# Transformer block: latent attention, sparse attention, gated mixing and product-key experts

A Trainium2 kernel in raw Bass, and a series of changes to it. Each change is traced through the code, then its result is given.

The kernel takes 512 tokens in `NT` = 4 tiles of 128 rows through the stages listed in `STAGES`, from index scores over both attentions, the output projections and the norm to the expert picks. PE, ACT and DVE walk the same list of units, interleaved with rounds of eight expert rows. SP loads each tile's queries into `qg` and `qb_t` and streams weights through the four slots of `ring`, while Pool gathers expert rows into `ub` and `vbuf` by indirect DMA. PE writes eight PSUM banks of 512 fp32 columns, which ACT and DVE empty into SBUF. Nothing orders the engines except counted semaphores, so each reuse of a bank, slot or view rests on a wait for an exact count.

## The inputs

The reference program's inputs, by name, type and shape:

~~~text
x: float32 [1, 512, 1024]
positions: int32 [1, 512]
w_in: float32 [1024, 4328]
b_in: float32 [4328]
mla_q_norm: float32 [768]
mla_kv_norm: float32 [256]
w_q_up: float32 [768, 768]
w_kv_up: float32 [256, 1024]
w_o_mla: float32 [512, 1024]
w_o_dsa: float32 [512, 1024]
rel_bias: float32 [32, 8]
w_out: float32 [1024, 1024]
ln1_g: float32 [1024]
ln1_b: float32 [1024]
w_peer_q: float32 [1024, 2048]
peer_sub_keys: float32 [8, 2, 128, 128]
peer_u: float32 [16384, 1024]
peer_v: float32 [16384, 1024]
ln2_g: float32 [1024]
ln2_b: float32 [1024]
~~~

## The kernel

This version passes the check below. Parts that the changes do not touch are left out, as marked.

~~~python
from contextlib import ExitStack
import numpy as np
import concourse.bass as bass
from concourse import mybir
F32 = mybir.dt.float32
BF16 = mybir.dt.bfloat16
I32 = mybir.dt.int32
U32 = mybir.dt.uint32
ALU = mybir.AluOpType
ACT = mybir.ActivationFunctionType
AX = mybir.AxisListType.X
P = 128
D = 1024
S = 512
KD = D // P
NT = S // P
H = 8
NOPE, ROPE, MV = 64, 32, 64
QR, KVR = 768, 256
HD = 64
TOPK = min(256, S // 4)
CHUNK = 64
NEXP_SIDE = 128
NPK = 16
SLOTS = H * NPK
MLA_SCALE = (NOPE + ROPE) ** -0.5
ALPHA = 2.0 ** 0.25
LN_EPS, RMS_EPS = 1e-5, 1e-6
NEG = -1.0e30
TAKEN = -3.0e38
GQ = 16
NG = P // GQ
NS = 32
QB_ = P // NS
STEPS = [(-10 ** 6, 15), (-90, 14), (-63, 13), (-45, 12), (-31, 11), (-22, 10), (-15, 9), (-11, 8), (-7, 7),
         (-6, 6), (-5, 5), (-4, 4), (-3, 3), (-2, 2), (-1, 1), (0, 0), (1, 17), (2, 18), (3, 19), (4, 20),
         (5, 21), (6, 22), (7, 23), (8, 24), (12, 25), (16, 26), (23, 27), (32, 28), (46, 29), (64, 30), (91, 31)]
C_KV, C_KR, C_QB = QR, QR + KVR, QR + KVR + ROPE
C_KB = C_QB + H * HD
C_QI = C_KB + 2 * HD
C_KI = C_QI + H * HD
C_GATE = C_KI + HD + H
FEATURES = ([[(C_KR, ROPE)] * 4, [(C_KB, P)], [(C_KI, HD + H)]]
# ... lines 44 to 47 left out
NF = len(FEATURES)
T_KR, T_KB, T_KI, T_C, T_QB, T_QI = 0, 1, 2, 3, 11, 15
C_ORDER = [4, 5, 6, 7, 0, 1, 2, 3]
LOADS = [(0, 3), (3, 4), (7, 4), (11, 4), (15, 4)]
WIDTH = [sum(w for _, w in f) for f in FEATURES]
RING_W = 1024 + NEXP_SIDE
CHUNKS = 32
CH = 8
OWN = (3, 7)
THEIRS = [k for k in range(CH) if k not in OWN]
CP, CV = len(THEIRS), len(OWN)
UR = 4
IR = 4
NR = SLOTS // CH
STAGES = [("index", 5, 1.8), ("mla", 10, 3.0), ("start", 1, 4.0), ("dsa", 12, 5.0), ("w_o", 10, 1.9),
          ("mix", 8, 1.8), ("norm", 1, 7.0), ("query", 21, 2.2), ("pairs", 9, 2.0), ("pick", 3, 5.0)]
FIRST_SLOT, SPAN = 0, 114
# ... lines 65 to 78 left out
UNITS_AHEAD, UNITS = spread()
# ... lines 80 to 110 left out
    def __init__(self, sem):
        self.sem, self.base, self.n = sem, 0, 0
    def then(self, ins, k=1):
        self.n += k
        ins.then_inc(self.sem, k)
    def now(self):
        return self.base + self.n
def build(nc, xT, x, positions, w_front, w_gate, cf, cb, bcol, bgate, gqcol, gkvcol, wq, wkv, wo, wout, wpq,
          rel_bias, ln, peer_u, peer_v, out):
    d_q = nc.dram_tensor("d_q", (NT, NOPE + ROPE, H * P), F32, kind="Internal").ap()
    d_qb = nc.dram_tensor("d_qb", (NT, HD, P * H), F32, kind="Internal").ap()
    d_qi = nc.dram_tensor("d_qi", (NT, HD, H * P), F32, kind="Internal").ap()
    d_gate = nc.dram_tensor("d_gate", (NT, P, 2 * D), F32, kind="Internal").ap()
    with ExitStack() as ctx:
        def sem(name):
            return ctx.enter_context(nc.semaphore(name))
        def on(stack, name, shape, dt=F32):
            return stack.enter_context(nc.sbuf_tensor(name, shape, dt))
# ... lines 129 to 144 left out
        V = on(keys, "V", [P, NT, H * MV])
# ... lines 146 to 178 left out
        qi_t = qg[0:HD, D:2 * D].rearrange("p (h n) -> p h n", h=H)
        gate_t = qg[:].rearrange("p (a n) -> p a n", a=2)
        qb_t = on(p2, "qb_t", [HD, P, H])
        x_t = on(p2, "x_t", [P, D])
        far = on(p2, "far", [P, S], BF16)
        drop = on(p2, "drop", [P, S], BF16)
        relu = on(p2, "relu", [P, 2, S])
        score = on(p2, "score", [P, S])
        m8 = on(p2, "m8", [P, 8])
        step = on(p2, "step", [P, 2, QB_, S], BF16)
        probs = on(p2, "probs", [P, 4, S])
        prob, probT = probs[:, 0:2, :], probs[:, 2:4, :]
        nmax = on(p2, "nmax", [P, 2, H])
        rsum = on(p2, "rsum", [P, 2, H])
        rinv = on(p2, "rinv", [P, 2, H])
        o_a = on(p2, "o_a", [P, H * MV])
        o_b = on(p2, "o_b", [P, NG // 2, HD])
        oaT = on(p2, "oaT", [P, 4, P])
        obT = on(p2, "obT", [P, 4, P])
        ring = on(p2, "ring", [P, 4, RING_W])
        mg = y
        mg2 = relu[:, 0, :]
        mT = on(p2, "mT", [P, KD, P])
        x1T = mT
        qp = on(p2, "qp", [P, 2, P])
        qpT = on(p2, "qpT", [P, 2, P])
        sk = probs[:].rearrange("p a b -> p (a b)").rearrange("p (j n) -> p j n", n=NEXP_SIDE)
        sk2 = on(p2, "sk2", [P, NEXP_SIDE])
        cand = step[:].rearrange("p a b c -> p (a b c)").bitcast(F32).rearrange("p (h n) -> p h n", h=H)
        cand2 = on(p2, "cand2", [P, NPK * NPK])
        v16 = on(p2, "v16", [P, 2 * H, NPK])
        i16 = on(p2, "i16", [P, 2 * H, NPK], U32)
        i16f = on(p2, "i16f", [P, 2 * H, NPK])
        top = on(p2, "top", [P, H, NPK])
        pick = on(p2, "pick", [P, H, NPK], U32)
        pab = on(p2, "pab", [P, 2, SLOTS], U32)
        pabf = on(p2, "pabf", [P, 2, SLOTS])
# ... lines 216 to 219 left out
        vbuf = on(p2, "vbuf", [P, CH, D])
        idxs = on(p2, "idxs", [P, IR, CH], I32)
        dots = on(p2, "dots", [P, CH])
        ga = on(p2, "ga", [P, 4, CH])
        wgt = on(p2, "wgt", [P, 2, CH])
        diag = on(p2, "diag", [P, CP, P])
        acc = on(p2, "acc", [P, D])
        p2.close()
        keys.close()
        bank = [ctx.enter_context(nc.psum_tensor(f"bank{i}", [P, 512], F32)) for i in range(8)]
# ... lines 230 to 247 left out
        NLOAD = len(LOADS) + 4
# ... lines 249 to 251 left out
        def emptied(eng, t):
            if t in by_dve:
                eng.wait_ge(z["dve_feat"], by_dve.index(t) + 1)
            if t in by_act:
                eng.wait_ge(z["act_feat"], by_act.index(t) + 1)
        @block.sync
        def _(sp):
# ... lines 259 to 278 left out
            load_w(1)
            sp.dma_start(posi[:], positions[0:1, :].to_broadcast([P, S])).then_inc(z["pos_in"], 16)
            with nc.allow_non_contiguous_dma(reason="a few hundred positions"):
                sp.dma_start(posci[:], positions[0, :].rearrange("(t p) -> p t", p=P)).then_inc(z["pos_in"], 16)
# ... lines 283 to 285 left out
            sp.dma_start(wkv_s[:], wkv).then_inc(z["wq_in"], 16)
            sp.dma_start(bgs, bgate[0:1, :].to_broadcast([P, 2 * D])).then_inc(z["bg_in"], 16)
            for n in range(2, len(LOADS)):
                load_w(n)
            sp.wait_ge(z["dve_feat"], by_dve.index(T_QB + 3) + 1)
            for t in range(NT):
                sp.dma_start(d_qb[t], stage_b[:, t * P:t * P + P, :].rearrange("p a b -> p (a b)")).then_inc(z["q_out"], 16)
# ... lines 293 to 314 left out
            for k in range(4):
                sp.dma_start(lnp[:, k, :], ln[k:k + 1, :].to_broadcast([P, D])).then_inc(z["lnp_in"], 16)
            def rows_out(t):
                sp.wait_ge(z["dve_ln"], t + 1)
                sp.dma_start(out[0, t * P:t * P + P, :], y[:]).then_inc(z["out_done"], 16)
            for t in range(NT):
                if t:
                    sp.wait_ge(z["dve_mg"], 2 * t)
                    sp.wait_ge(z["pe_lgb"], NG * t)
                sp.dma_start(qg[0:HD, D:2 * D], d_qi[t]).then_inc(z["q_in"], 16)
                sp.dma_start(qg[0:NOPE + ROPE, 0:D], d_q[t]).then_inc(z["q_in"], 16)
                sp.dma_start(qb_t[:].rearrange("p n h -> p (n h)"), d_qb[t]).then_inc(z["q_in"], 16)
                for c in range(CHUNKS):
# ... lines 328 to 335 left out
                    if t or c >= 4:
                        mt, mc = divmod(CHUNKS * t + c - 4, CHUNKS)
                        if mc < 8:
                            sp.wait_ge(z["pe_wo"], 8 * mt + mc + 1)
                        elif mc < 16:
                            sp.wait_ge(z["pe_mix"], 8 * mt + mc - 7)
                        else:
                            sp.wait_ge(z["pe_sk"], 16 * mt + mc - 15)
                    src = wo[:, c, :] if c < 8 else wout[:, c - 8, :] if c < 16 else wpq[:, c - 16, :]
                    sp.dma_start(ring[:, c % 4, 0:1024 if c < 16 else RING_W], src).then_inc(ring_in[c % 4], 16)
            for t in range(NT - 2, NT):
                rows_out(t)
            sp.wait_ge(z["out_done"], 16 * NT)
        @block.gpsimd
        def _(pool):
            regs = [pool.alloc_register(n) for n in ("next_t", "next_r", "next_u", "next_p", "next_v")]
            next_t, next_r, next_u, next_p, next_v = regs
            for r in (next_t, next_r):
                pool.reg_mov(r, 1)
            for r in (next_u, next_p, next_v):
                pool.reg_mov(r, 2)
            def turn(name, count):
                pool.wait_ge(z[name], pool.snap(count))
                pool.reg_add(count, count, 1)
            def rounds(first, start):
                for e in range(IR):
                    pool.tensor_copy(idxs[:, e, :], eidx[:].rearrange("p t s -> p (t s)")[:, bass.ds(first * CH + e * CH, CH)]).then_inc(z["pool_idx"], 1)
                    turn("pool_idx", next_r)
                    for k in range(CH):
                        turn("dve_dot", next_u)
                        pool.indirect_dma_start(out=ub[:, k % UR, :], out_offset=None, in_=peer_u[:, :],
                                                in_offset=bass.IndirectOffsetOnAxis(ap=idxs[:, e, k:k + 1], axis=0)).then_inc(u_in[k % UR], 16)
                        if not (start and e == 0):
                            row_v((e - 1) % IR, k)
            def row_v(e, k, last=False):
                if last:
                    n = (NT * NR - 1) * (CV if k in OWN else CP) + (OWN if k in OWN else THEIRS).index(k)
                    pool.wait_ge(z["dve_acc" if k in OWN else "pe_acc"], n + 2)
                elif k in OWN:
                    turn("dve_acc", next_v)
                else:
                    turn("pe_acc", next_p)
                pool.indirect_dma_start(out=vbuf[:, k, :], out_offset=None, in_=peer_v[:, :],
                                        in_offset=bass.IndirectOffsetOnAxis(ap=idxs[:, e, k:k + 1], axis=0)).then_inc(v_in[k], 16)
            turn("dve_sel", next_t)
            rounds(0, True)
            with pool.Fori(1, NR // IR) as four:
                rounds(four * IR, False)
            with pool.Fori(1, NT) as t:
                turn("dve_sel", next_t)
                with pool.Fori(0, NR // IR) as four:
                    rounds(t * NR + four * IR, False)
            for k in range(CH):
                row_v(IR - 1, k, last=True)
        @block.tensor
        def _(pe):
            loaded = {}
            def w_ready(n):
                if n not in loaded:
                    loaded[n] = True
                    pe.wait_ge(w_in_s[n % 2], 16 * (n // 2 + 1))
            def mm(o, a, b, first, last, **kw):
                return pe.matmul(o, a, b, start=first, stop=last, **kw)
            pe.wait_ge(z["kc_in"], 32)
            pe.wait_ge(z["xT_in"], 64)
            ssq = {}
            def sum_squares(c):
                j = len(ssq)
                ssq[c] = j
                pe.wait_ge(z["act_sq"], j + 1)
                isq = C_ORDER[j] < 6
                same = [i for i in range(8) if (C_ORDER[i] < 6) == isq]
                mm(bank[4 if isq else 5][:], kf[:, K_ONE:K_ONE + P], sq[:, j % 2, :], j == same[0], j == same[-1]).then_inc(z["pe_ssq"], 1)
            for n, (a, cnt) in enumerate(LOADS):
                w_ready(n)
                off = 0
                width = sum(WIDTH[a:a + cnt])
                for t in range(a, a + cnt):
# ... lines 414 to 416 left out
                    for k in range(KD):
                        ins = mm(bank[t % 4][0:w, :], wring[:, n % 2, k * width + off:k * width + off + w], xT_s[:, k, :], k == 0, k == KD - 1)
                    ins.then_inc(z["pe_feat"], 1)
                    off += w
# ... lines 421 to 428 left out
            pe.wait_ge(z["pos_in"], 64)
            mm(bank[7][:, 0:H], kf[0:32, K_D4:K_D4 + P], relb[:], True, True).then_inc(z["pe_bias"], 1)
            pe.wait_ge(z["dve_pos"], 1)
            mm(bank[7][:, 128:256], kf[0:QB_, K_E4:K_E4 + P], posqf[:], True, True).then_inc(z["pe_bias"], 1)
            emptied(pe, 0)
            emptied(pe, NF - 4)
            mm(bank[(NF - 4) % 4][:], kf[:, K_ROT:K_ROT + P], tmp[:, 0, :], True, True).then_inc(z["pe_rot"], 1)
            pe.wait_ge(z["wq_in"], 32)
            pe.wait_ge(z["dve_rn"], 2)
            UB = [(NF - 3) % 4, (NF - 2) % 4, (NF - 1) % 4]
# ... lines 439 to 448 left out
            for j in range(2):
                pe.wait_ge(z["dve_up"], 5 + j)
                mm(bank[4 + j][:], kf[:, K_ROT:K_ROT + P], tmp[:, 2 + j, :], True, True).then_inc(z["pe_rot"], 1)
            for j in range(4):
                b = bank[UB[j % 3]]
# ... lines 454 to 482 left out
            def dot(t, h):
                m = H * t + h
                if m >= 2:
                    pe.wait_ge(z["act_relu"], m - 1)
                mm(bank[2 + h % 2][:], qi_t[:, h, :], kiT[:], True, True).then_inc(z["pe_dot"], 1)
            def mla_logits(t, h):
                n = H * t + h
                if n >= 2:
                    pe.wait_ge(z["act_p"], n - 1)
                mm(bank[h % 2][:], q_t[:, h, :], kT[:, h, :], True, False)
                mm(bank[h % 2][:], kb[:, 0:P], far[:], False, True).then_inc(z["pe_lg"], 1)
            def turn(src, o, k):
                for j in range(4):
                    ins = pe.transpose(o[:, j * P:j * P + P], src[:, k, j * P:j * P + P], ident)
                return ins
            def index(t, i):
                if i == 0:
                    pe.wait_ge(z["q_in"], 16 * 3 * (t + 1))
                    if t:
                        pe.wait_ge(z["act_qpT"], 16 * t)
                        pe.wait_ge(z["act_sk"], 16 * t)
                    else:
                        pe.wait_ge(z["act_v"], NT)
                        pe.wait_ge(z["dve_gate"], 16)
                if i < H // 2:
                    dot(t, 2 * i)
                    dot(t, 2 * i + 1)
                else:
                    pe.wait_ge(z["dve_far"], t + 1)
                    mla_logits(t, 0)
# ... lines 513 to 529 left out
            def dsa_logits(t, i):
                n = NG * t + i
                b = bank[i % 2]
                if i < 2:
                    pe.wait_ge(z["act_p"], H * (t + 1))
                else:
                    pe.wait_ge(z["act_pb"], n - 1)
                mm(b[:], qb_t[:, GQ * i:GQ * i + GQ, :].rearrange("p q h -> p (q h)"), kbT[:], True, False, skip_group_check=True)
                pe.wait_ge(z["dve_step"], n + 1)
                for g in range(QB_):
                    for part in range(3):
                        mm(b[32 * g:32 * g + 32, :], bias_w[:, part, :], step[:, i % 2, g, :], False, False, skip_group_check=True)
                pe.wait_ge(z["dve_drop"], t + 1)
                mm(b[:], kb[:, P * (1 + i):P * (2 + i)], drop[:], False, True, skip_group_check=True).then_inc(z["pe_lgb"], 1)
            def dsa(t, i):
                if i == 0:
                    pe.wait_ge(z["dve_oa"], t + 1)
                    for j in range(4):
                        ins = pe.transpose(bank[5][:, j * P:j * P + P], o_a[:, j * P:j * P + P], ident)
                    ins.then_inc(z["pe_oaT"], 1)
                    dsa_logits(t, 0)
                    pe.wait_ge(z["act_pT"], H * (t + 1))
                if 1 <= i <= NG:
                    j = i - 1
                    pe.wait_ge(z["act_pb"], NG * t + j + 1)
                    if j >= 2:
                        pe.wait_ge(z["act_pTb"], NG * t + j - 1)
                    turn(prob, bank[2 + j % 2], j % 2).then_inc(z["pe_pTb"], 1)
                if 2 <= i <= NG + 1:
                    j = i - 2
                    pe.wait_ge(z["act_pTb"], NG * t + j + 1)
                    if j == 4:
                        pe.wait_ge(z["act_oaT"], t + 1)
                    for k in range(4):
                        ins = mm(bank[4 + j // 4][:, j % 4 * HD:j % 4 * HD + HD], probT[:, j % 2, k * P:k * P + P], vb[:, k, :], k == 0, k == 3)
                    ins.then_inc(z["pe_pvb"], 1)
                if i in (7, 11):
                    j = i // 4 - 1
                    pe.wait_ge(z["dve_ob"], 2 * t + j + 1)
                    if j:
                        pe.wait_ge(z["act_obT"], 4 * t + 2)
                    for q in range(4):
                        ins = pe.transpose(bank[4][0:HD, q * P:q * P + P], o_b[:, q, :], ident)
                    ins.then_inc(z["pe_obT"], 1)
                if i + 1 < NG:
                    dsa_logits(t, i + 1)
            def ring_wait(t, c):
                pe.wait_ge(ring_in[c % 4], 16 * (CHUNKS // 4 * t + c // 4 + 1))
            def w_o(t, c):
                if c == 0:
                    pe.wait_ge(z["act_obT"], 4 * (t + 1))
                    pe.wait_ge(z["act_pb"], NG * (t + 1))
                    pe.wait_ge(z["act_pTb"], NG * (t + 1))
                if c < 8:
                    half, br, quarter = c // 4, (c // 2) % 2, c % 2
                    ring_wait(t, c)
                    o = bank[2 * half + br][:, quarter * 256:quarter * 256 + 256]
                    src = obT if br else oaT
                    for k in range(4):
                        ins = mm(o, src[:, k, :], ring[:, c % 4, k * 256:k * 256 + 256], k == 0, k == 3)
                    ins.then_inc(z["pe_wo"], 1)
                if c == 7:
                    merged_turn(t, 0)
                if c == 9:
                    merged_turn(t, 1)
            def merged_turn(t, j):
                pe.wait_ge(z["dve_mg"], 2 * t + j + 1)
                for k in range(4):
                    ins = pe.transpose(bank[4 + j][:, k * P:k * P + P], mg[:, (4 * j + k) * P:(4 * j + k + 1) * P], ident)
                ins.then_inc(z["pe_mT"], 1)
            def mix(t, c):
                if c == 0:
                    pe.wait_ge(z["act_mT"], 2 * (t + 1))
                ring_wait(t, 8 + c)
                for k in range(KD):
                    ins = mm(bank[c // 4][:, (c % 4) * P:(c % 4) * P + P], mT[:, k, :], ring[:, c % 4, k * P:k * P + P], k == 0, k == KD - 1)
                ins.then_inc(z["pe_mix"], 1)
            def x1_turn(t):
                pe.wait_ge(z["dve_x1"], t + 1)
                for j in range(2):
                    for k in range(4):
                        ins = pe.transpose(bank[2 + j][:, k * P:k * P + P], x1[:, t % 2, (4 * j + k) * P:(4 * j + k + 1) * P], ident)
                    ins.then_inc(z["pe_x1T"], 1)
            def peer_query(t, j):
                n = 16 * t + j
                if j >= 2:
                    pe.wait_ge(z["act_qp"], n - 1)
                else:
                    pe.wait_ge(z["act_x1T"], 2 * (t + 1))
                ring_wait(t, 16 + j)
                for k in range(KD):
                    ins = mm(bank[j % 2][:, 0:P], x1T[:, k, :], ring[:, j % 4, k * P:k * P + P], k == 0, k == KD - 1)
                ins.then_inc(z["pe_qp"], 1)
            def peer_scores(t, j):
                n = 16 * t + j
                if j < 16:
                    pe.wait_ge(z["act_qp"], n + 1)
                    if j >= 2:
                        pe.wait_ge(z["act_qpT"], n - 1)
                    pe.transpose(bank[2 + j % 2][:, 0:P], qp[:, j % 2, :], ident).then_inc(z["pe_qpT"], 1)
                    if j + 2 < 16:
                        peer_query(t, j + 2)
                if 1 <= j <= 16:
                    pe.wait_ge(z["act_qpT"], n)
                    if j >= 3:
                        pe.wait_ge(z["act_sk"], n - 2)
                    mm(bank[4 + (j - 1) % 2][:, 0:P], qpT[:, (j - 1) % 2, :], ring[:, (j - 1) % 4, 1024:RING_W], True, True).then_inc(z["pe_sk"], 1)
            def query(t, i):
                if i == 0:
                    x1_turn(t)
                elif i == 1:
                    peer_query(t, 0)
                    peer_query(t, 1)
                else:
                    peer_scores(t, i - 2)
            stages = dict(index=index, mla=mla, dsa=dsa, w_o=w_o, mix=mix, query=query)
            def unit(t, stage, i):
                if stage in stages:
                    stages[stage](t, i)
            for u in UNITS_AHEAD:
                unit(*u)
            pe.nop().then_inc(z["pe_acc"], CP + 1)
            for r in range(NT * NR):
                for k in range(CH):
                    if k in THEIRS:
                        n = THEIRS.index(k)
                        first, last = r % NR == 0 and n == 0, r % NR == NR - 1 and n == CP - 1
                        pe.wait_ge(z["act_diag"], r * CP + n + 1)
                        pe.wait_ge(v_in[k], r * 16 + 16)
                        if first and r:
                            pe.wait_ge(z["dve_pre"], r // NR)
                        for j in range(2):
                            ins = mm(bank[6 + j][:], diag[:, n, :], vbuf[:, k, j * 512:j * 512 + 512], first, last)
                        ins.then_inc(z["pe_acc"], 1)
                    for u in UNITS.get(r * CH + k, []):
                        unit(*u)
        @block.scalar
        def _(act):
# ... lines 668 to 688 left out
            for j in range(4):
                act.wait_ge(z["pe_up"], 7 + j)
                UB = [(NF - 3) % 4, (NF - 2) % 4, (NF - 1) % 4]
                for e in range(2):
                    ins = act.activation(kT[0:NOPE, 2 * j + e, :], bank[UB[j % 3]][HD * e:HD * e + HD, :], ACT.Copy)
                ins.then_inc(z["act_up"], 1)
            for t in range(NT):
                act.wait_ge(z["pe_up"], 11 + t)
                act.activation(V[:, t, :], bank[UB[(t + 1) % 3]][:], ACT.Copy).then_inc(z["act_v"], 1)
            for n in range(16):
                act.wait_ge(z["dve_gate"], n + 1)
                if n >= 2:
                    act.wait_ge(gate_dma[n % 2], 16 * (n // 2))
                act.activation(gsig[:, n % 2, :], gsum[:, n % 2, :], ACT.Sigmoid).then_inc(z["act_gate"], 1)
            for i in range(2):
                act.wait_ge(gate_dma[i], 16 * 8)
            act.wait_ge(z["q_out"], 16 * 12)
            def index(t, i):
                if i == 0 and t:
                    act.wait_ge(z["dve_mg"], 2 * t)
                if i < H // 2:
                    for h in (2 * i, 2 * i + 1):
                        m = H * t + h
                        act.wait_ge(z["pe_dot"], m + 1)
                        if m >= 2:
                            act.wait_ge(z["dve_ixa"], m - 1)
                        act.activation(relu[:, h % 2, :], bank[2 + h % 2][:], ACT.Relu, scale=HD ** -0.5).then_inc(z["act_relu"], 1)
            def mla(t, i):
                if 1 <= i <= H:
                    h = i - 1
                    act.wait_ge(z["pe_pT"], H * t + h + 1)
                    if h >= 2:
                        act.wait_ge(z["pe_pv"], H * t + h - 1)
                    elif t:
                        act.wait_ge(z["pe_pvb"], NG * t)
                    act.activation(probT[:, h % 2, :], bank[2 + h % 2][:], ACT.Copy).then_inc(z["act_pT"], 1)
                if i < H:
                    act.wait_ge(z["dve_nm"], H * t + i + 1)
                    if i >= 2:
                        act.wait_ge(z["pe_pT"], H * t + i - 1)
                    elif t:
                        act.wait_ge(z["pe_pTb"], NG * t)
                        act.wait_ge(z["dve_cand"], t)
                    act.activation(prob[:, i % 2, :], bank[i % 2][:], ACT.Exp, bias=nmax[:, 0, i:i + 1], accum_out=rsum[:, 0, i:i + 1]).then_inc(z["act_p"], 1)
            def turned(t, j):
                act.wait_ge(z["pe_obT"], 2 * t + j + 1)
                for e in range(2):
                    src = bank[4][0:HD, :].rearrange("p (q k two) -> p two k q", two=2, k=4)[:, e, :, :]
                    act.activation(obT[HD * e:HD * e + HD, :, 64 * j:64 * j + 64], src, ACT.Copy).then_inc(z["act_obT"], 1)
            def dsa(t, i):
                if i == 0:
                    act.wait_ge(z["pe_oaT"], t + 1)
                    if t:
                        act.wait_ge(z["pe_wo"], 8 * t)
                    act.activation(oaT[:].rearrange("p k n -> p (k n)"), bank[5][:], ACT.Copy).then_inc(z["act_oaT"], 1)
                if i == NG:
                    turned(t, 0)
                if 1 <= i <= NG:
                    j = i - 1
                    act.wait_ge(z["pe_pTb"], NG * t + j + 1)
                    if j >= 2:
                        act.wait_ge(z["pe_pvb"], NG * t + j - 1)
                    else:
                        act.wait_ge(z["pe_pv"], H * (t + 1))
                    act.activation(probT[:, j % 2, :], bank[2 + j % 2][:], ACT.Copy).then_inc(z["act_pTb"], 1)
                if i < NG:
                    act.wait_ge(z["dve_nmb"], NG * t + i + 1)
                    if i >= 2:
                        act.wait_ge(z["pe_pTb"], NG * t + i - 1)
                    else:
                        act.wait_ge(z["pe_pT"], H * (t + 1))
                    act.activation(prob[:, i % 2, :], bank[i % 2][:], ACT.Exp, bias=nmax[:, 1, i:i + 1], accum_out=rsum[:, 1, i:i + 1]).then_inc(z["act_pb"], 1)
                if i == NG + 3:
                    turned(t, 1)
            def merged(t, j):
                act.wait_ge(z["pe_mT"], 2 * t + j + 1)
                if t:
                    act.wait_ge(z["pe_qp"], 16 * t)
                act.activation(mT[:, 4 * j:4 * j + 4, :].rearrange("p k n -> p (k n)"), bank[4 + j][:], ACT.Copy).then_inc(z["act_mT"], 1)
            norms = [0]
            def deviations(junk):
                norms[0] += 1
                act.wait_ge(z["dve_mean"], norms[0])
                act.activation(junk, y[:], ACT.Square, bias=lst[:, 3:4], accum_out=lst[:, 4:5]).then_inc(z["act_var"], 1)
                act.wait_ge(z["dve_rv"], norms[0])
                act.activation(lst[:, 6:7], lst[:, 5:6], ACT.Sqrt).then_inc(z["act_std"], 1)
            def x1_turned(t, j):
                act.wait_ge(z["pe_x1T"], 2 * t + j + 1)
                act.activation(x1T[:, 4 * j:4 * j + 4, :].rearrange("p k n -> p (k n)"), bank[2 + j][:], ACT.Copy).then_inc(z["act_x1T"], 1)
# ... lines 778 to 792 left out
            def w_o(t, c):
                if c == 7:
                    merged(t, 0)
                if c == 9:
                    merged(t, 1)
            def first_norm(t, i):
                act.wait_ge(z["pe_mix"], 8 * (t + 1))
                deviations(mT[:].rearrange("p k n -> p (k n)"))
            def query(t, i):
                if i == 0:
                    x1_turned(t, 0)
                    x1_turned(t, 1)
                elif i >= 2:
                    peer_scores(t, i - 2)
            def pairs(t, i):
                if i == H:
                    act.wait_ge(z["dve_top"], t + 1)
                    act.activation(eab[:, 0, :], eab[:, 0, :], ACT.Exp).then_inc(z["act_e"], 1)
            stages = dict(index=index, mla=mla, dsa=dsa, w_o=w_o, norm=first_norm, query=query, pairs=pairs)
            def unit(t, stage, i):
                if stage in stages:
                    stages[stage](t, i)
            for u in UNITS_AHEAD:
                unit(*u)
            for r in range(NT * NR):
# ... lines 818 to 820 left out
                for n, k in enumerate(THEIRS):
                    if r:
                        act.wait_ge(z["pe_acc"], (r - 1) * CP + n + 1 + CP + 1)
                    act.activation(diag[:, n, :], kf[:, K_ID:K_ID + P], ACT.Copy, scale=wgt[:, r % 2, k:k + 1]).then_inc(z["act_diag"], 1)
                if r and r % NR == 0:
# ... lines 826 to 831 left out
        def _(dve):
            own = Signal(z["dve0"])
            def link(ins):
                own.then(ins)
                dve.wait_ge(own.sem, own.now())
            told = {}
            def chained(ins, name, at=None):
                told[name] = told.get(name, 0) + 1
                ins.then_inc(z[name], 1)
                dve.wait_ge(z[name], told[name] if at is None else at)
            TS, TT, STT = dve.tensor_scalar, dve.tensor_tensor, dve.scalar_tensor_tensor
            dve.wait_ge(z["kc_in"], 32)
# ... lines 844 to 850 left out
            MAGIC, TWO_PI = 12582912.0, 6.283185307179586
# ... lines 852 to 854 left out
            PI_LO = 3.14159250
# ... lines 856 to 875 left out
            def latent(j):
                t, c = T_C + j, C_ORDER[j]
                dve.wait_ge(z["act_sq"], j + 1)
                chained(TS(lat[:, c, :], bank[t % 4][:], bc[:, t:t + 1], bc[:, NF + c:NF + c + 1], ALU.add, ALU.mult), "dve_feat")
            def rms(i, bk, width, after, factor):
                dve.wait_ge(z["pe_ssq"], after)
                chained(TS(rn[:, i, :], bank[bk][:], 1.0 / width, RMS_EPS, ALU.mult, ALU.add), "dve_var")
                dve.wait_ge(z["act_rms"], i + 1)
                link(dve.reciprocal(rn[:, i, :], rn[:, i, :]))
                if factor != 1.0:
                    link(TS(rn[:, i, :], rn[:, i, :], factor, None, ALU.mult))
# ... lines 887 to 905 left out
            dve.wait_ge(z["pe_vbT"], 1)
            dve.tensor_copy(vb[:].rearrange("p t d -> p (t d)"), bank[6][:, 0:256]).then_inc(z["dve_vb"], 1)
            dve.tensor_copy(wi[:].rearrange("p t d -> p (t d)"), bank[6][:, 256:256 + NT * H]).then_inc(z["dve_vb"], 1)
            dve.wait_ge(z["pe_bias"], 2)
# ... lines 910 to 918 left out
            ROTB = bank[(NF - 4) % 4]
# ... lines 920 to 923 left out
            UB = [(NF - 3) % 4, (NF - 2) % 4, (NF - 1) % 4]
# ... lines 925 to 960 left out
            def norm(dst, gain):
                norms[0] += 1
                link(TT(lst[:, 2:3], lst[:, 0:1], lst[:, 1:2], ALU.add))
                chained(TS(lst[:, 3:4], lst[:, 2:3], -1.0 / D, None, ALU.mult), "dve_mean")
                dve.wait_ge(z["act_var"], norms[0])
                chained(TS(lst[:, 5:6], lst[:, 4:5], 1.0 / D, LN_EPS, ALU.mult, ALU.add), "dve_rv")
                dve.wait_ge(z["act_std"], norms[0])
                link(dve.reciprocal(lst[:, 7:8], lst[:, 6:7]))
                link(TS(y[:], y[:], lst[:, 3:4], lst[:, 7:8], ALU.add, ALU.mult))
                link(TT(y[:], y[:], lnp[:, gain, :], ALU.mult))
                return TT(dst, y[:], lnp[:, gain + 1, :], ALU.add)
            def index(t, i):
                if i == 0:
                    if t:
                        dve.wait_ge(z["pe_lg"], H * t)
                    chained(TS(far[:], chunk_row[:], chunk_col[:, t:t + 1], None, ALU.is_gt), "dve_far")
                    return
                for h in (2 * i - 2, 2 * i - 1):
                    dve.wait_ge(z["act_relu"], H * t + h + 1)
                    if h == 0:
                        ins = TS(score[:], relu[:, 0, :], wi[:, t, 0:1], None, ALU.mult)
                    else:
                        ins = STT(score[:], relu[:, h % 2, :], wi[:, t, h:h + 1], score[:], ALU.mult, ALU.add)
                    chained(ins, "dve_ixa")
                if i == H // 2:
                    link(STT(score[:], far[:], NEG, score[:], ALU.mult, ALU.add))
            def take():
                link(dve.max(m8[:], score[:]))
                link(dve.match_replace(score[:], m8[:], score[:], TAKEN))
            def logits_max(b, o, ready, n, done):
                dve.wait_ge(z[ready], n + 1)
                dve.tensor_reduce(o, b[:], AX, ALU.max, negate=True).then_inc(z[done], 1)
            def mla(t, i):
                if i < H:
                    logits_max(bank[i % 2], nmax[:, 0, i:i + 1], "pe_lg", H * t + i, "dve_nm")
                    for _ in range(TOPK // 8 // H):
                        take()
            def steps(t, i):
                n = NG * t + i
                if n >= 2:
                    dve.wait_ge(z["pe_lgb"], n - 1)
                for g in range(QB_):
                    c = (P * t + GQ * i) // QB_ + g
                    ins = TS(step[:, i % 2, g, :], pos_row[:], step_at[:, c:c + 1], None, ALU.is_ge)
                ins.then_inc(z["dve_step"], 1)
            def start(t, i):
                if t:
                    dve.wait_ge(z["pe_lgb"], NG * t)
                chained(STT(drop[:], score[:], TAKEN / 1.5, far[:], ALU.is_gt, ALU.max), "dve_drop")
                steps(t, 0)
                steps(t, 1)
                dve.wait_ge(z["act_p"], H * (t + 1))
                link(dve.reciprocal(rinv[:, 0, :], rsum[:, 0, :]))
                dve.wait_ge(z["pe_pv"], H * (t + 1))
                chained(TT(o_a[:].rearrange("p (h d) -> p h d", h=H), bank[4][:].rearrange("p (h d) -> p h d", h=H),
                           rinv[:, 0, :].unsqueeze(2).to_broadcast([P, H, MV]), ALU.mult), "dve_oa")
            def dsa(t, i):
                if i < NG:
                    logits_max(bank[i % 2], nmax[:, 1, i:i + 1], "pe_lgb", NG * t + i, "dve_nmb")
                    if i + 2 < NG:
                        steps(t, i + 2)
                if i in (6, 10):
                    j = i // 4 - 1
                    dve.wait_ge(z["act_pb"], NG * t + 4 * j + 4)
                    link(dve.reciprocal(rinv[:, 1, 4 * j:4 * j + 4], rsum[:, 1, 4 * j:4 * j + 4]))
                    dve.wait_ge(z["pe_pvb"], NG * t + 4 * j + 4)
                    if 2 * t + j:
                        dve.wait_ge(z["pe_obT"], 2 * t + j)
                    chained(TT(o_b[:], bank[4 + j][:, 0:256].rearrange("p (q d) -> p q d", d=HD),
                               rinv[:, 1, 4 * j:4 * j + 4].unsqueeze(2).to_broadcast([P, 4, HD]), ALU.mult), "dve_ob")
            def w_o(t, c):
                if c == 5:
                    merge(t, 0)
                if c == 8:
                    merge(t, 1)
            def merge(t, j):
                cols = slice(512 * j, 512 * j + 512)
                dve.wait_ge(z["pe_wo"], 8 * t + 4 * j + 4)
                dve.wait_ge(z["g_in"], 16 * 2 * (t + 1))
                if t >= 2:
                    dve.wait_ge(z["out_done"], 16 * (t - 1))
                link(TT(mg[:, cols], bank[2 * j][:], gate_t[:, 0, cols], ALU.mult))
                link(TT(mg2, bank[2 * j + 1][:], gate_t[:, 1, cols], ALU.mult))
                chained(TT(mg[:, cols], mg[:, cols], mg2, ALU.add), "dve_mg")
            def half_mixed(t, j):
                cols = slice(512 * j, 512 * j + 512)
                dve.wait_ge(z["pe_mix"], 8 * t + 4 * j + 4)
                chained(STT(y[:, cols], x_t[:, cols], ALPHA, bank[j][:], ALU.mult, ALU.add, accum_out=lst[:, j:j + 1]), "dve_y")
            def mix(t, c):
                if c == 6:
                    half_mixed(t, 0)
            def first_norm(t, i):
                half_mixed(t, 1)
                dve.wait_ge(z["lnp_in"], 64)
                chained(norm(x1[:, t % 2, :], 0), "dve_x1")
            def side(t, j):
                dve.wait_ge(z["act_sk"], 16 * t + j + 1)
                link(dve.max(v16[:, j, 0:8], sk[:, j, :]))
                link(dve.match_replace(sk2[:], v16[:, j, 0:8], sk[:, j, :], TAKEN))
                dve.max_index(i16[:, j, 0:8], v16[:, j, 0:8], sk[:, j, :])
                link(dve.max(v16[:, j, 8:16], sk2[:]))
                ins = dve.max_index(i16[:, j, 8:16], v16[:, j, 8:16], sk2[:])
                if j < 2 * H - 1:
                    link(ins)
                else:
                    chained(ins, "dve_cand")
            def query(t, i):
                if 0 <= i - 5 < 2 * H:
                    side(t, i - 5)
            def pairs(t, h):
                vv = v16[:].rearrange("p (h s) k -> p h s k", s=2)
                if h == 0:
                    dve.wait_ge(z["pe_lgb"], NG * (t + 1))
                    link(TT(cand.rearrange("p h (a b) -> p h a b", b=NPK), vv[:, :, 0, :].unsqueeze(3).to_broadcast([P, H, NPK, NPK]),
                            vv[:, :, 1, :].unsqueeze(2).to_broadcast([P, H, NPK, NPK]), ALU.add))
                if h < H:
# ... lines 1077 to 1111 left out
            def unit(t, stage, i):
                stages[stage](t, i)
            def dot_rows(r, k):
                dve.wait_ge(u_in[k % UR], 16 * (CH // UR * r + k // UR + 1))
                dve.tensor_tensor_reduce(ub[:, k % UR, :], ub[:, k % UR, :], x1[:, r // NR % 2, :], 1.0, 0.0, ALU.mult, ALU.add,
                                         dots[:, k:k + 1]).then_inc(z["dve_dot"], 1)
            def weights(r):
                t, c = divmod(r, NR)
                dve.wait_ge(z["dve_dot"], r * CH + CH + UR + 1)
                link(TT(ga[:, 0, :], dots[:], dots[:], ALU.mult))
                link(TS(ga[:, 0, :], ga[:, 0, :], 0.044715, 1.0, ALU.mult, ALU.add))
                chained(TT(ga[:, 1, :], ga[:, 0, :], dots[:], ALU.mult), "dve_tin")
                link(STT(ga[:, 3, :], dots[:], 0.5, gw[:, t, c * CH:c * CH + CH], ALU.mult, ALU.mult))
                dve.wait_ge(z["act_th"], r + 1)
                if r >= 2:
                    dve.wait_ge(z["act_diag"], (r - 1) * CP)
                chained(STT(wgt[:, r % 2, :], ga[:, 2, :], 1.0, ga[:, 3, :], ALU.add, ALU.mult), "dve_w")
            def own_sum(r, k):
                n = OWN.index(k)
                dve.wait_ge(v_in[k], 16 * (r + 1))
                w = wgt[:, r % 2, k:k + 1]
                if r % NR == 0 and n == 0:
                    ins = TS(acc[:], vbuf[:, k, :], w, None, ALU.mult)
                else:
                    ins = STT(acc[:], vbuf[:, k, :], w, acc[:], ALU.mult, ALU.add)
                chained(ins, "dve_acc", r * CV + n + 1 + CV + 1)
            def second_norm(t):
                if t:
                    dve.wait_ge(z["out_done"], 16 * t)
                dve.wait_ge(z["pe_acc"], NR * CP * (t + 1) + CP + 1)
                for j in range(2):
                    cols = slice(512 * j, 512 * j + 512)
# ... lines 1144 to 1151 left out
            dve.nop().then_inc(z["dve_dot"], UR + 1)
            dve.nop().then_inc(z["dve_acc"], CV + 1)
            for r in range(NT * NR + 1):
                for k in range(CH):
# ... lines 1156 to 1166 left out
def kernel(**inputs):
# ... lines 1168 to 1171 left out
    def chunks(w, k):
        return w.reshape(k, P, -1).transpose(1, 0, 2)
    w_in = chunks(a["w_in"], KD)
    b_in = a["b_in"]
    def gather(m, parts):
        return np.concatenate([m[..., c:c + w] for c, w in parts], axis=-1)
# ... lines 1178 to 1202 left out
    args = [nc.dram_tensor(f"in_{k}", v.shape, mybir.dt.from_np(v.dtype), kind="ExternalInput").ap() for k, v in arrays.items()]
    out = nc.dram_tensor("out_0", (1, S, D), F32, kind="ExternalOutput").ap()
# ... lines 1205 to 1208 left out
~~~

## The check

Each version is built for the chip and then run in the instruction-level simulator with its race detector on. The run must end, and the outputs must be finite and agree with the reference within bounds. A version can fail by a data race (a PSUM bank conflict among them), a semaphore race, a deadlock, NaN or inf, wrong values, a read of memory that it has not written, or a refusal by the build. The simulator fills memory that was never written with NaN and refuses most reads of bytes that still belong to an earlier tile.

## Change 1, to the kernel above

~~~diff
--- before.py
+++ after.py
@@ -704,8 +704,6 @@
                 act.wait_ge(gate_dma[i], 16 * 8)
             act.wait_ge(z["q_out"], 16 * 12)
             def index(t, i):
-                if i == 0 and t:
-                    act.wait_ge(z["dve_mg"], 2 * t)
                 if i < H // 2:
                     for h in (2 * i, 2 * i + 1):
                         m = H * t + h
@@ -1040,8 +1038,8 @@
                 if t >= 2:
                     dve.wait_ge(z["out_done"], 16 * (t - 1))
                 link(TT(mg[:, cols], bank[2 * j][:], gate_t[:, 0, cols], ALU.mult))
-                link(TT(mg2, bank[2 * j + 1][:], gate_t[:, 1, cols], ALU.mult))
-                chained(TT(mg[:, cols], mg[:, cols], mg2, ALU.add), "dve_mg")
+                link(TT(mg2[:], bank[2 * j + 1][:], gate_t[:, 1, cols], ALU.mult))
+                chained(TT(mg[:, cols], mg[:, cols], mg2[:], ALU.add), "dve_mg")
             def half_mixed(t, j):
                 cols = slice(512 * j, 512 * j + 512)
                 dve.wait_ge(z["pe_mix"], 8 * t + 4 * j + 4)
~~~

The change removes the ACT wait on `dve_mg` at the head of `index` and indexes `mg2` as `mg2[:]` in `merge`. Two things are to be checked: whether every ACT write to `relu[:, 0, :]` for a tile comes after `merge` of the tile before has read `mg2`, and whether `mg2[:]` on the view `relu[:, 0, :]` names the same elements with the shape `merge` needs.

The last read of `mg2` in `merge` is the DVE instruction that raises `dve_mg`, twice a tile, so a count of `2 * t` means tiles 0 to t - 1 are through with it. SP passes `sp.wait_ge(z["dve_mg"], 2 * t)` before it issues the three DMAs of tile t on `q_in`. Earlier tiles supply only 48t of that count, so PE's `pe.wait_ge(z["q_in"], 16 * 3 * (t + 1))` needs all three. `dot(t, 0)` stands behind that wait and brings `pe_dot` to 8t + 1, which ACT awaits before its first write of `relu[:, 0, :]`. The writes for h = 2, 4 and 6 await higher counts. The chain DVE, SP, PE, ACT puts all of them after the read.

`relu` is `[P, 2, S]` with S = 512, so `relu[:, 0, :]` is already a view of 128 by 512. `[:]` takes its whole leading dimension and leaves offset and steps alone. `mg[:, cols]`, `bank[2 * j + 1][:]` and `gate_t[:, 1, cols]` are also 512 wide, so elements and shapes agree.

Verdict: it passes the check.

Result: the version passed the check.

## Change 2, on top of change 1

~~~diff
--- before.py
+++ after.py
@@ -192,12 +192,12 @@
         rsum = on(p2, "rsum", [P, 2, H])
         rinv = on(p2, "rinv", [P, 2, H])
         o_a = on(p2, "o_a", [P, H * MV])
-        o_b = on(p2, "o_b", [P, NG // 2, HD])
+        o_b = on(p2, "o_b", [P, 2, HD])
         oaT = on(p2, "oaT", [P, 4, P])
         obT = on(p2, "obT", [P, 4, P])
         ring = on(p2, "ring", [P, 4, RING_W])
         mg = y
-        mg2 = relu[:, 0, :]
+        mg2 = on(p2, "mg2", [P, 512])
         mT = on(p2, "mT", [P, KD, P])
         x1T = mT
         qp = on(p2, "qp", [P, 2, P])
@@ -367,11 +367,8 @@
                                                 in_offset=bass.IndirectOffsetOnAxis(ap=idxs[:, e, k:k + 1], axis=0)).then_inc(u_in[k % UR], 16)
                         if not (start and e == 0):
                             row_v((e - 1) % IR, k)
-            def row_v(e, k, last=False):
-                if last:
-                    n = (NT * NR - 1) * (CV if k in OWN else CP) + (OWN if k in OWN else THEIRS).index(k)
-                    pool.wait_ge(z["dve_acc" if k in OWN else "pe_acc"], n + 2)
-                elif k in OWN:
+            def row_v(e, k):
+                if k in OWN:
                     turn("dve_acc", next_v)
                 else:
                     turn("pe_acc", next_p)
@@ -386,7 +383,7 @@
                 with pool.Fori(0, NR // IR) as four:
                     rounds(t * NR + four * IR, False)
             for k in range(CH):
-                row_v(IR - 1, k, last=True)
+                row_v(IR - 1, k)
         @block.tensor
         def _(pe):
             loaded = {}
@@ -558,19 +555,17 @@
                 if 2 <= i <= NG + 1:
                     j = i - 2
                     pe.wait_ge(z["act_pTb"], NG * t + j + 1)
-                    if j == 4:
+                    for k in range(4):
+                        ins = mm(bank[4][:, j * HD:j * HD + HD], probT[:, j % 2, k * P:k * P + P], vb[:, k, :], k == 0, k == 3)
+                    ins.then_inc(z["pe_pvb"], 1)
+                if i >= 4:
+                    j = i - 4
+                    pe.wait_ge(z["dve_ob"], NG * t + j + 1)
+                    if j % 4 == 0:
                         pe.wait_ge(z["act_oaT"], t + 1)
-                    for k in range(4):
-                        ins = mm(bank[4 + j // 4][:, j % 4 * HD:j % 4 * HD + HD], probT[:, j % 2, k * P:k * P + P], vb[:, k, :], k == 0, k == 3)
-                    ins.then_inc(z["pe_pvb"], 1)
-                if i in (7, 11):
-                    j = i // 4 - 1
-                    pe.wait_ge(z["dve_ob"], 2 * t + j + 1)
-                    if j:
-                        pe.wait_ge(z["act_obT"], 4 * t + 2)
-                    for q in range(4):
-                        ins = pe.transpose(bank[4][0:HD, q * P:q * P + P], o_b[:, q, :], ident)
-                    ins.then_inc(z["pe_obT"], 1)
+                        if j:
+                            pe.wait_ge(z["act_obT"], 4 * t + 2)
+                    pe.transpose(bank[5][0:HD, (j % 4) * P:(j % 4) * P + P], o_b[:, j % 2, :], ident).then_inc(z["pe_obT"], 1)
                 if i + 1 < NG:
                     dsa_logits(t, i + 1)
             def ring_wait(t, c):
@@ -729,9 +724,9 @@
                         act.wait_ge(z["dve_cand"], t)
                     act.activation(prob[:, i % 2, :], bank[i % 2][:], ACT.Exp, bias=nmax[:, 0, i:i + 1], accum_out=rsum[:, 0, i:i + 1]).then_inc(z["act_p"], 1)
             def turned(t, j):
-                act.wait_ge(z["pe_obT"], 2 * t + j + 1)
+                act.wait_ge(z["pe_obT"], NG * t + 4 * j + 4)
                 for e in range(2):
-                    src = bank[4][0:HD, :].rearrange("p (q k two) -> p two k q", two=2, k=4)[:, e, :, :]
+                    src = bank[5][0:HD, :].rearrange("p (q k two) -> p two k q", two=2, k=4)[:, e, :, :]
                     act.activation(obT[HD * e:HD * e + HD, :, 64 * j:64 * j + 64], src, ACT.Copy).then_inc(z["act_obT"], 1)
             def dsa(t, i):
                 if i == 0:
@@ -1017,15 +1012,14 @@
                     logits_max(bank[i % 2], nmax[:, 1, i:i + 1], "pe_lgb", NG * t + i, "dve_nmb")
                     if i + 2 < NG:
                         steps(t, i + 2)
-                if i in (6, 10):
-                    j = i // 4 - 1
-                    dve.wait_ge(z["act_pb"], NG * t + 4 * j + 4)
-                    link(dve.reciprocal(rinv[:, 1, 4 * j:4 * j + 4], rsum[:, 1, 4 * j:4 * j + 4]))
-                    dve.wait_ge(z["pe_pvb"], NG * t + 4 * j + 4)
-                    if 2 * t + j:
-                        dve.wait_ge(z["pe_obT"], 2 * t + j)
-                    chained(TT(o_b[:], bank[4 + j][:, 0:256].rearrange("p (q d) -> p q d", d=HD),
-                               rinv[:, 1, 4 * j:4 * j + 4].unsqueeze(2).to_broadcast([P, 4, HD]), ALU.mult), "dve_ob")
+                if 3 <= i < NG + 3:
+                    j = i - 3
+                    dve.wait_ge(z["act_pb"], NG * t + j + 1)
+                    link(dve.reciprocal(rinv[:, 1, j:j + 1], rsum[:, 1, j:j + 1]))
+                    dve.wait_ge(z["pe_pvb"], NG * t + j + 1)
+                    if j >= 2:
+                        dve.wait_ge(z["pe_obT"], NG * t + j - 1)
+                    chained(TS(o_b[:, j % 2, :], bank[4][:, j * HD:j * HD + HD], rinv[:, 1, j:j + 1], None, ALU.mult), "dve_ob")
             def w_o(t, c):
                 if c == 5:
                     merge(t, 0)
~~~

The change handles `o_b` one group at a time through two slots, moves the accumulation to `bank[4]` and the transposes to `bank[5]`, gives `mg2` its own buffer, and drops `last` from `row_v`. Two things are to be checked: whether `dve_ob` and `pe_obT` keep each `o_b` slot until it is read and can always be reached, and whether `bank[4]` and `bank[5]` are overwritten only after their readers finish.

DVE writes group j to slot j % 2 of `o_b` and, from j = 2, first waits for `pe_obT` of `NG * t + j - 1`, so group j - 2 has been transposed. PE transposes group j at step j + 4 after `dve_ob` of `NG * t + j + 1`, which DVE raises at its step j + 3. Both counts grow by eight a tile, and for j = 0 and 1 of a later tile the wait on `pe_pvb` stands behind PE's transposes of the tile before, so the slots hold.

In `bank[5]` the waits on `act_oaT` and, at j = 4, on `act_obT` of `4 * t + 2` put ACT's copies before the next transposes. `bank[4]` takes all eight groups, 64 columns each, group j at PE step j + 2. DVE reads group 0 at its step 3, once `pe_pvb` is 1. PE writes group 1 at step 3 and group 2 at step 4, and its first wait on `dve_ob` stands after group 2. The waits ahead of it, `act_pb` of 4 and `act_pTb` of 3, reach back only to DVE's `logits_max` of step 3, which precedes the read.

So DVE's read and PE's write in `bank[4]` are unordered. The Trainium skill's page "PSUM — Partial Sum Buffer" says such a pair collides even in disjoint columns.

Verdict: it fails with a data race.

Result: the version failed with a data race.

~~~text
PsumBankConflict: PSUM bank conflict (core 0): DVE READ(bank4) and the earlier PE WRITE(bank4) both use PSUM bank 4, partitions 0-31, and nothing orders them: the earlier instruction is PE instruction #543 and engine DVE is only synchronized with PE instructions through #513. Two engines may not access one 2048-byte PSUM bank within the same 32-partition quadrant at the same time, reads included and whether or not their bytes overlap (here partitions 0-127 on PE and 0-127 on DVE): the bank is one single-ported RAM per partition and the hardware does not arbitrate. On trn2 the NEFF runs to completion and NRT reports TRAINIUM_NC_ERROR_TYPE_PSUM_COLLISION (NRT_EXEC_COMPLETED_WITH_ERR, code 1004), a colliding read can return corrupted data and a colliding Activation or DVE write is mostly dropped; measured for every pairing of a PE write, an Activation read or write and a DVE read or write in one block, clean across quadrants and across banks. Order the two with a semaphore wait, or put them on different banks. (neuron-cc's scheduler fences such pairs, in a pass concourse does not run; Tile serializes the accesses to each PSUM bank.)
[cut]
~~~

## Change 3, to the kernel above

~~~diff
--- before.py
+++ after.py
@@ -731,9 +731,9 @@
                         act.wait_ge(z["dve_cand"], t)
                     act.activation(prob[:, i % 2, :], bank[i % 2][:], ACT.Exp, bias=nmax[:, 0, i:i + 1], accum_out=rsum[:, 0, i:i + 1]).then_inc(z["act_p"], 1)
             def turned(t, j):
-                act.wait_ge(z["pe_obT"], 2 * t + j + 1)
+                act.wait_ge(z["pe_obT"], NG * t + 4 * j + 4)
                 for e in range(2):
-                    src = bank[4][0:HD, :].rearrange("p (q k two) -> p two k q", two=2, k=4)[:, e, :, :]
+                    src = bank[5][0:HD, :].rearrange("p (q k two) -> p two k q", two=2, k=4)[:, e, :, :]
                     act.activation(obT[HD * e:HD * e + HD, :, 64 * j:64 * j + 64], src, ACT.Copy).then_inc(z["act_obT"], 1)
             def dsa(t, i):
                 if i == 0:
~~~

The change makes `turned` on ACT wait for `pe_obT` to reach `NG * t + 4 * j + 4` and copy into `obT` from `bank[5]` instead of `bank[4]`. Two things are to be checked: whether `bank[5][0:HD, :]` holds the transposed `o_b` of half `j` when `turned` reads it, and whether the increments PE makes to `pe_obT` reach the count that `turned` waits for.

PE still writes the transposes with `pe.transpose(bank[4][0:HD, q * P:q * P + P], o_b[:, q, :], ident)`. `bank[5]` takes the transposes of `o_a` at step 0 and then, through `bank[4 + j // 4]`, the sums of groups 4 to 7 in columns 0 to 255. So `turned` names a bank that never holds transposed `o_b`. That fault is not reached, because the wait on `pe_obT` stands in front of the copy.

PE raises `pe_obT` once at step 7 and once at step 11, two a tile. For t = 0 and j = 0, ACT at step 8 asks for 4 while the count is 1. `turned(t, 0)` stands ahead of that step's copy of group 7 into `probT`, so `act_pTb` stays at 7.

PE gets through step 8, which needs `act_pb` of 8 and `act_pTb` of 7, both given by ACT's step 7. At step 9 group 7 needs `act_pTb` of 8, and PE stops before step 11. ACT waits for PE and PE for ACT; even the second increment would make only 2.

Verdict: it deadlocks.

Result: the version deadlocked.

~~~text
DeadlockException: Deadlock detected!
simulate(): machine quiescent with 23 timeline(s) still parked — deadlock:
  Core 0: PE waits for ACT, ACT waits for PE.
  The program has branches, so an instruction said to be still to come may never run.
  Core 0: PE is stuck at I-2704 (Matmult, kernel.py:398): act_pTb (Sem161) is 7 and must be >= 8. ACT I-7162 (Activation, kernel.py:753) would add 1, but comes 3 instructions after I-7158, where ACT is stuck; 24 more instructions would add to it.
  Core 0: ACT is stuck at I-7158 (Activation, kernel.py:737): pe_obT (Sem164) is 1 and must be >= 4. PE I-2713 (Matmult, kernel.py:572) would add 1, but comes 8 instructions after I-2704, where PE is stuck; 6 more instructions would add to it.
[cut]
~~~

## Change 4, to the kernel above

~~~diff
--- before.py
+++ after.py
@@ -704,8 +704,6 @@
                 act.wait_ge(gate_dma[i], 16 * 8)
             act.wait_ge(z["q_out"], 16 * 12)
             def index(t, i):
-                if i == 0 and t:
-                    act.wait_ge(z["dve_mg"], 2 * t)
                 if i < H // 2:
                     for h in (2 * i, 2 * i + 1):
                         m = H * t + h
~~~

The change removes the wait on `dve_mg` that ACT made at the start of `index` for every tile after the first. Two things are to be checked: whether ACT writes `relu[:, 0, :]` only after `merge` of the tile before has finished with `mg2`, and whether `pe_dot` can count a tile's first product only after `dve_mg` has reached `2 * t`.

ACT writes `relu[:, 0, :]` for h = 0, 2, 4 and 6, each behind `act.wait_ge(z["pe_dot"], m + 1)` with m = 8t + h. DVE uses the same bytes as `mg2` in `merge`, and the instruction that reads `mg2` last is the one that raises `dve_mg`. With two halves a tile, `2 * t` is reached only when tiles 0 to t - 1 have finished both reads. The question is then whether 8t + 1 on `pe_dot` implies that count.

`dot` adds one per product, so tiles before t give 8t and the next one must come from `dot(t, 0)`. PE's `index` first waits for `q_in` of `16 * 3 * (t + 1)`. Each tile has three DMAs of 16 on `q_in`, so all three of tile t must have landed. SP issues them only after `sp.wait_ge(z["dve_mg"], 2 * t)`.

Hence the first product of tile t, and ACT's write after it, follow the last read of `mg2`. The wait that was removed asked for a count already implied by the one that stays.

Verdict: it passes the check.

Result: the version passed the check.

## Change 5, on top of change 4

~~~diff
--- before.py
+++ after.py
@@ -558,19 +558,17 @@
                 if 2 <= i <= NG + 1:
                     j = i - 2
                     pe.wait_ge(z["act_pTb"], NG * t + j + 1)
-                    if j == 4:
+                    for k in range(4):
+                        ins = mm(bank[4][:, j * HD:j * HD + HD], probT[:, j % 2, k * P:k * P + P], vb[:, k, :], k == 0, k == 3)
+                    ins.then_inc(z["pe_pvb"], 1)
+                if i >= 4:
+                    j = i - 4
+                    pe.wait_ge(z["dve_ob"], NG * t + j + 1)
+                    if j % 4 == 0:
                         pe.wait_ge(z["act_oaT"], t + 1)
-                    for k in range(4):
-                        ins = mm(bank[4 + j // 4][:, j % 4 * HD:j % 4 * HD + HD], probT[:, j % 2, k * P:k * P + P], vb[:, k, :], k == 0, k == 3)
-                    ins.then_inc(z["pe_pvb"], 1)
-                if i in (7, 11):
-                    j = i // 4 - 1
-                    pe.wait_ge(z["dve_ob"], 2 * t + j + 1)
-                    if j:
-                        pe.wait_ge(z["act_obT"], 4 * t + 2)
-                    for q in range(4):
-                        ins = pe.transpose(bank[4][0:HD, q * P:q * P + P], o_b[:, q, :], ident)
-                    ins.then_inc(z["pe_obT"], 1)
+                        if j:
+                            pe.wait_ge(z["act_obT"], 4 * t + 2)
+                    pe.transpose(bank[5][0:HD, (j % 4) * P:(j % 4) * P + P], o_b[:, j % 2, :], ident).then_inc(z["pe_obT"], 1)
                 if i + 1 < NG:
                     dsa_logits(t, i + 1)
             def ring_wait(t, c):
~~~

The change makes PE accumulate all groups of `dsa` in `bank[4]` and transpose `o_b[:, j % 2, :]` group by group into `bank[5]`, waiting on `dve_ob` and raising `pe_obT` per group. Two things are to be checked: whether DVE and ACT read the banks and `o_b` slots that PE now uses, and whether DVE raises `dve_ob` to `NG * t + j + 1` for every group.

DVE still multiplies by halves: it reads `bank[4 + j][:, 0:256]` and writes all four slots of `o_b`. PE now puts groups 4 to 7 in columns 256 to 511 of `bank[4]` and transposes only slots 0 and 1, while `turned` on ACT copies from `bank[4][0:HD, :]` and the transposes go to `bank[5]`. Those places disagree and would give wrong values, but DVE first writes `o_b` at step 6 and ACT reaches `turned` at step 8, so the counts below stop the engines earlier.

DVE raises `dve_ob` at steps 6 and 10 only, two a tile against the eight that PE expects. In tile 0 PE issues the logits of groups 0 and 1 at step 0 and of one more group at each of steps 1 to 3, so `pe_lgb` is 5. At step 4 it waits for `dve_ob` of 1, ahead of `dsa_logits(t, i + 1)` for group 5.

DVE at step 5 runs `logits_max`, which needs `pe_lgb` of 6. Its first increment of `dve_ob` lies one step further on. PE waits for DVE, DVE waits for PE, and neither count moves again.

Verdict: it deadlocks.

Result: the version deadlocked.

~~~text
DeadlockException: Deadlock detected!
simulate(): machine quiescent with 12 timeline(s) still parked — deadlock:
  Core 0: DVE waits for PE, PE waits for DVE.
  The program has branches, so an instruction said to be still to come may never run.
  Core 0: DVE is stuck at I-9557 (TensorReduce, kernel.py:988): pe_lgb (Sem157) is 5 and must be >= 6. PE I-2621 (Matmult, kernel.py:398) would add 1, but comes 15 instructions after I-2603, where PE is stuck; 26 more instructions would add to it.
  Core 0: PE is stuck at I-2603 (EventSemaphore, just before kernel.py:571): dve_ob (Sem163) is 0 and must be >= 1. DVE I-9569 (TensorTensor, kernel.py:1025) would add 1, but comes 8 instructions after I-9557, where DVE is stuck; 7 more instructions would add to it.
[cut]
~~~
